# A change to a kernel

A Trainium2 kernel in Tile. Each change is traced through the code before it is run; then its result is given, and at the end why.

## The inputs

From the reference program:

~~~python
D_MODEL = 1024
BATCH = 1
SEQ = 512
DEPTH = 1
PLE_DIM = 256
RMS_EPS = 1e-6
ROPE_THETA = 10000.0
RET_HEADS = 8
RET_DK = D_MODEL // RET_HEADS
RET_DV = 2 * RET_DK
RET_CHUNK = 128
RET_QK_W = RET_HEADS * RET_DK
RET_V_W = RET_HEADS * RET_DV
NSA_HEADS = 16
NSA_GROUPS = 2
NSA_HPG = NSA_HEADS // NSA_GROUPS
NSA_DH = 64
NSA_Q_W = NSA_HEADS * NSA_DH
NSA_KV_W = NSA_GROUPS * NSA_DH
NSA_GATE_W = 3 * NSA_HEADS
CMP_LEN = 32
CMP_STRIDE = 16
CMP_HIDDEN = 256
SEL_BLOCK = 64
SEL_TOPN = 8
WINDOW = 512
NSA_QBLOCK = 64
FORCE_SCORE = 1e6
NEG_INF = -1e30
MLP_HIDDEN = 4 * D_MODEL
IN_SPLITS = [RET_QK_W, RET_QK_W, RET_V_W, RET_V_W, NSA_Q_W] + [NSA_KV_W] * 6 + [NSA_GATE_W]
D_IN = sum(IN_SPLITS)
kernel_name = "hybrid_retention_nsa_gated_block"
_drawn_inputs = setup_inputs
def setup_inputs(seed: int = 0) -> dict:
    key = jax.random.key(seed)
    ks = jax.random.split(key, 24)
    nrm = lambda k, shape, fan_in: jax.random.normal(k, shape, jnp.float32) * (fan_in ** -0.5)
    gain = lambda k, shape: 1.0 + 0.02 * jax.random.normal(k, shape, jnp.float32)
    L = DEPTH
    offs = jax.random.randint(ks[2], (BATCH, 1), 0, 1024, dtype=jnp.int32)
    return {
        "x": jax.random.normal(ks[0], (BATCH, SEQ, D_MODEL), jnp.float32),
        "p": jax.random.normal(ks[1], (DEPTH, BATCH, SEQ, PLE_DIM), jnp.float32),
        "positions": offs + jnp.arange(SEQ, dtype=jnp.int32)[None, :],
        "norm_mix_g": gain(ks[3], (L, D_MODEL)),
        "w_in": nrm(ks[4], (L, D_MODEL, D_IN), D_MODEL),
        "ret_gn_g": gain(ks[5], (L, RET_V_W)),
        "w_ret_o": nrm(ks[6], (L, RET_V_W, D_MODEL), RET_V_W),
        "cmp_pe_k": 0.1 * jax.random.normal(ks[7], (L, CMP_LEN, NSA_DH), jnp.float32),
        "cmp_k_w1": nrm(ks[8], (L, CMP_LEN * NSA_DH, CMP_HIDDEN), CMP_LEN * NSA_DH),
        "cmp_k_w2": nrm(ks[9], (L, CMP_HIDDEN, NSA_DH), CMP_HIDDEN),
        "cmp_pe_v": 0.1 * jax.random.normal(ks[10], (L, CMP_LEN, NSA_DH), jnp.float32),
        "cmp_v_w1": nrm(ks[11], (L, CMP_LEN * NSA_DH, CMP_HIDDEN), CMP_LEN * NSA_DH),
        "cmp_v_w2": nrm(ks[12], (L, CMP_HIDDEN, NSA_DH), CMP_HIDDEN),
        "w_nsa_o": nrm(ks[13], (L, NSA_Q_W, D_MODEL), NSA_Q_W),
        "w_merge_gate": nrm(ks[14], (L, D_MODEL, 2 * D_MODEL), D_MODEL),
        "w_out": nrm(ks[15], (L, D_MODEL, D_MODEL), D_MODEL),
        "norm_mlp_g": gain(ks[16], (L, D_MODEL)),
        "w_mlp_up": nrm(ks[17], (L, D_MODEL, MLP_HIDDEN), D_MODEL),
        "w_mlp_down": nrm(ks[18], (L, MLP_HIDDEN, D_MODEL), MLP_HIDDEN),
        "norm_ple_g": gain(ks[19], (L, D_MODEL)),
        "w_ple_gate": nrm(ks[20], (L, D_MODEL, D_MODEL), D_MODEL),
        "w_ple_proj": nrm(ks[21], (L, PLE_DIM, D_MODEL), PLE_DIM),
        "norm_final_g": gain(ks[22], (D_MODEL,)),
    }
def setup_inputs(seed=0):
    import zlib
    import numpy as np
    out = dict(_drawn_inputs(seed))
    spreads = {}
    factors = {'norm_mix_g': 4.362,
     'ret_gn_g': 8.0,
     'cmp_pe_k': 22.559,
     'cmp_pe_v': 30.16,
     'norm_mlp_g': 12.611,
     'norm_ple_g': 200.0,
     'norm_final_g': 22.487,
     'w_ple_gate': 21.688,
     'p': 8.0,
     'w_ple_proj': 8.0}
    for name, (base, spread) in spreads.items():
        noise = np.random.default_rng([zlib.crc32(name.encode()), seed]).standard_normal(out[name].shape)
        drawn = base * np.exp(spread * noise) if base else spread * noise
        out[name] = __import__('jax').numpy.asarray(drawn.astype(out[name].dtype))
    for name, factor in factors.items():
        out[name] = (out[name] * factor).astype(out[name].dtype)
    return out
~~~

## The kernel

This version passes the check below. Parts that the changes do not touch are left out, as marked.

~~~python
from contextlib import ExitStack
import numpy as np
import concourse.bass as bass
import concourse.tile as tile
from concourse import mybir
F32 = mybir.dt.float32
F32R = mybir.dt.float32r
I32 = mybir.dt.int32
AF = mybir.ActivationFunctionType
ALU = mybir.AluOpType
AX = mybir.AxisListType
PSUM = bass.MemoryType.PSUM
# ... lines 13 to 42 left out
class Item:
    def __init__(self, cost, pe=None, post=None, parts=(), look=None, apart=False):
        self.cost, self.pe, self.post, self.parts = cost, pe, post, tuple(parts)
        self.apart = apart
        self.look = (4 - len(self.parts) if self.parts else 0) if look is None else look
def weave(a, b):
# ... lines 49 to 51 left out
    while a or b:
        if not b or (a and ca / ta <= cb / tb):
            ca += a[0].cost
            out.append(a.pop(0))
        else:
            cb += b[0].cost
            out.append(b.pop(0))
    return out
class Op:
    def __init__(self, eng, cost, fn, deps=(), prio=0.0, take=(), give=()):
        self.eng, self.cost, self.fn, self.deps, self.prio = eng, cost, fn, [d for d in deps if d], prio
        self.take, self.give = tuple(take), tuple(give)
        self.end = None
def arrange(ops, rings):
# ... lines 66 to 68 left out
    slot, out = {}, []
    ops = list(ops)
    while ops:
        best = None
        for i, op in enumerate(ops):
# ... lines 74 to 81 left out
            for tag in op.take:
# ... lines 83 to 91 left out
        op = ops.pop(i)
        op.end = free[op.eng] = t + op.cost
        for tag in op.take:
# ... lines 95 to 103 left out
def _layer_kernel(ctx, tc, a, out):
# ... lines 105 to 114 left out
    def close(*names):
        for n in names:
            open_pools.pop(n).__exit__(None, None, None)
    const = open_("const", bufs=1)
    wp = open_("wp", bufs=2)
    sm = open_("sm", bufs=2)
# ... lines 121 to 163 left out
    def run(items):
        for it in items:
            order.extend(it.parts)
# ... lines 167 to 170 left out
        for it in items:
# ... lines 172 to 185 left out
            if it.pe and it.cost > 0.25:
                for fn in [deferred.pop(0) for _ in range(len(deferred))]:
# ... lines 188 to 190 left out
    def mm3(ps, sh, sl, mh, ml, first, last):
        pe.matmul(ps, sh, mh, start=first, stop=False)
        pe.matmul(ps, sh, ml, start=False, stop=False)
        pe.matmul(ps, sl, mh, start=False, stop=last)
# ... lines 195 to 237 left out
    def parts(pool_, t, tag, name, late=False, **kw):
# ... lines 239 to 242 left out
        if late:
# ... lines 244 to 275 left out
    items = []
    add = items.append
# ... lines 278 to 418 left out
        add(Item(0, None, lambda k=k: make_h(k + 2) if k + 2 <= KT else None))
# ... lines 420 to 477 left out
    items += [vc[0], table_n[1], vc[1], Item(0, lambda: close("nw", "a0"))]
    items += dense("t", [Piece(a["w_nsa"][0])], hs, post_kc)
    items += dense("d", [Piece(a["w_nsa"][2])], hs, post_key(0))
    items += dense("v", [Piece(a["w_nsa"][3])], hs, post_key(1))
# ... lines 482 to 554 left out
    def rope_ret(h, which):
        def post(ps):
# ... lines 557 to 564 left out
            R[h][which] = parts(rw, t1, "r" + which, "r" + which, late=True)
# ... lines 566 to 605 left out
    def head_core(h):
# ... lines 607 to 609 left out
        def inner(m2):
# ... lines 611 to 617 left out
            def post():
                for i in range(2):
# ... lines 620 to 623 left out
                    r["in"].append(parts(P_["rw"], t[:, :n], f"in{mb}", "in", late=True))
# ... lines 625 to 645 left out
            on = r["on"] = P_["rw"].tile([P, NQ, 256], F32, tag="on", name="on")
# ... lines 647 to 683 left out
    def mixed(dense_items, core_items, at=(2, 3, 5, 8)):
        o, core, n = [], dict(zip(at, core_items)), 0
        for it in dense_items:
            o.append(it)
            if it.cost > 2:
                n += 1
                if n in core:
                    o.append(core.pop(n))
        return o + list(core.values())
    d0 = head_dense(0)
    items.append(Item(0, ret_start))
# ... lines 695 to 697 left out
    for it in d0:
        add(it)
        if it.cost > 2:
            if steps:
                items += steps.pop(0)
# ... lines 703 to 708 left out
    for h in range(1, NH):
# ... lines 710 to 715 left out
        items += its
        if h % 2 == 0:
            items += ret_out(h // 2 - 1)
# ... lines 719 to 742 left out
    items += mixed(sum((q_items(i, "dv"[i % 2]) for i in range(3)), []), head_core(NH - 1), (2, 3, 4, 6))
    add(Item(0, lambda: close("rw")))
    items += weave(q_items(3, "t"), ret_out(3))
# ... lines 746 to 752 left out
    class Unit:
# ... lines 754 to 854 left out
        def out(self, i):
            kb, br = self.blocks[i]
            w = T["vcat"][:, br, self.g, kb, :]
            hi, lo = self.pt.pop(i)
# ... lines 859 to 869 left out
        def ops(self, index, q_ready, before):
# ... lines 871 to 879 left out
            for j in range(4):
                first = j == 0
                s.append(op("pe", cols / 1200 + 0.11 + 0.85 * (first and qt == 3), lambda j=j: self.scores(j), q_ready + s[-1:],
                            take=["s"] + [tag] * first + ["t"] * (first and qt == 3)))
# ... lines 884 to 891 left out
            tc_ = op("pe", 0.44, self.turn_c, [gated, before], take=["t"])
            hc = op("act", 0.48, self.high_c, [tc_], take=["pch"])
            lc = op("dve", 0.6, self.low_c, [hc], give=[("t", tc_)])
            last = op("pe", 0.22, self.out_c, [lc], take=["v"], give=[("pch", hc)])
            first, t = last, tc_
            for i in range(nb):
                t = op("pe", 0.44, lambda i=i: self.turn(i), [scale[i], t], take=["t"], give=[(tag, s[0])] * (i == nb - 1))
                hi = op("act", 0.48, lambda i=i: self.high(i), [t], take=["pth"])
                lo = op("dve", 0.6, lambda i=i: self.low(i), [hi], take=["ptl"], give=[("t", t)])
                last = op("pe", 0.43, lambda i=i: self.out(i), [lo, last], give=[("pth", hi), ("ptl", lo)])
            low = op("act", 0.48, self.take_low, [last], take=["ol"])
            op("dve", 0.67, self.take_sum, [low], give=[("ol", low), ("v", first)])
            return out, s, t
    def fill_ops(p, prio, post):
# ... lines 906 to 910 left out
        raw = op("dma", 3.5, None, take=["raw"])
        his, los = [], []
        for i in range(2):
            his.append(op("act", 0.52, lambda i=i: split_part(p, i, False), [raw], take=["hi"], prio=prio - 2))
            los.append(op(("pool", "dve")[i], (1.23, 0.6)[i], lambda i=i: split_part(p, i, True, (pool, dve)[i]), his[-1:] + los[-1:], take=["lo"], give=[("raw", raw)] * i, prio=prio - 2))
        last = None
        for k, it in enumerate(dense("d", [p], hs, lambda ps: st.update(ps=ps), 8)):
            i = k // 4
            last = op("pe", 0.65, it, [los[i], last], take=["d"] * (k == 0), give=[("hi", his[i]), ("lo", los[i])] * (k % 4 == 3))
            if k == 0:
                first = last
        post(op, lambda: st["ps"], last, first)
        return out
    def gate_ret(n, prio):
        o = lambda: T["o_ret"][:, n, :]
        def post(op, ps, last, first):
            th = op("act", 0.48, lambda: act.activation(ps(), ps(), AF.Tanh, scale=0.5), [last])
# ... lines 928 to 930 left out
    def gate_nsa(n, prio):
# ... lines 932 to 934 left out
        def post(op, ps, last, first):
            op("act", 0.48, lambda: tanh(ps), [last], give=[("d", first)])
# ... lines 937 to 939 left out
    def q_fill(i, prio):
        quad, pr = i // 2, i % 2
        def post(op, ps, last, first):
            rope, hi, lo = q_rope(quad, pr, ps)
            r = op("dve", 2.0, rope, [last], take=["nr"], give=[("d", first)])
            x = op("pool", 1.25, None, [r])
            h = op("act", 1.04, hi, [x], take=["q"] * (pr == 0))
# ... lines 947 to 953 left out
    for quad in (0, 1):
        q_taken[quad] = Op("dma", 0.0, None, take=["q"])
    ops = [q_taken[0], q_taken[1]] + sum(fill, [])
    scored, turned = {}, None
    for i, u in enumerate(units):
        mine, s_, turned = u.ops(i, q_done[u.quad], turned)
        ops += mine
        scored.setdefault(u.quad, []).extend(s_)
    for quad, s_ in scored.items():
# ... lines 963 to 1003 left out
    for q, it in enumerate(gate_items(3) + gate_items(3 + 1)):
        items += [it, Item(0, None, lambda q=q: nsa_parts(q))]
    for n in range(KT):
        items += merge_items(n)
        if n + 3 + 2 < KT:
            items += gate_items(n + 3 + 2)
# ... lines 1010 to 1030 left out
    for n in range(KT):
# ... lines 1032 to 1038 left out
        items += dense(next_bank(), [Piece(a["w_out"][n])], (lambda: ms, KT), post_x)
# ... lines 1040 to 1071 left out
        T["x2t"] = fp.tile([P, NQ, D], F32, name="x2t")
        T["ss2"] = fp.tile([P, NQ, 3], F32, name="ss2")
        open_("hid", bufs=1, side="right")
    def load_pp():
        sp.dma_start(T["ppf"], pp_dram)
        sp.dma_start(T["gf"], a["norm_final_g"].broadcast_to([P, D]))
    add(Item(0, mlp_start))
    items += ups[0] + [token_rstd(("acc1",), "n1")] + ups[1] + [bc, Item(0, None, posts[0]), Item(0, None, posts[1])]
    items += sum(ups[2:], [])
    items += sum((down(0, n) for n in range(KT)), [])
    add(Item(0, load_pp))
    items += sum((up(1, i) for i in range(16)), [])
    items += sum((down(1, n) for n in range(KT)), [])
    def ple_start():
        close("hid")
        open_("fw", bufs=1, side="right")
        for p in w_pg[1]:
            issue(p)
    add(Item(0, ple_start))
    def turn_x(t, f2):
        f = slice(f2 * S, (f2 + 1) * S)
        def go():
            T["xt"] = bank("t")
            for k in range(4):
                pe.transpose(T["xt"][:, k * P : (k + 1) * P], T["x1"][4 * f2 + k][:, t * P : (t + 1) * P], ident)
        return Item(0.44, go, lambda: dve.tensor_tensor(T["x2t"][:, t, f], T["xt"], T["ppf"][:, t, f], op=ALU.add))
    def rhalf():
        T["rh"] = sm.tile([P, NQ], F32, tag="rh", name="rh")
        dve.tensor_scalar_mul(T["rh"], T["n2"], 0.5)
    pw = {}
    def finish(t, c0, c1, ps, col):
        f = slice(c0, c1)
        x = lambda: T["x2t"][:, t, f]
        st = {}
        def gate_():
            st["th"] = P_["ew"].tile([P, S], F32, tag="t1", name="pth")
            act.activation(st["th"][:, : c1 - c0], ps(), AF.Tanh, scale=T["rh"][:, t : t + 1])
        def take():
            th = st["th"][:, : c1 - c0]
            dve.tensor_tensor(th, th, T["ppf"][:, t, f], op=ALU.mult)
            dve.tensor_tensor(x(), x(), th, op=ALU.add)
        def square():
            sq = P_["ew"].tile([P, S], F32, tag="sq", name="sq")
            act.activation(sq[:, : c1 - c0], x(), AF.Square, accum_out=T["ss2"][:, t, col : col + 1])
            pool.tensor_tensor(x(), x(), T["gf"][:, f], op=ALU.mult)
        return gate_, take, square
    def deliver(t, cols):
        st = {}
        def factors():
            ss = T["ss2"][:, t, :]
            v = sm.tile([P, 1], F32, tag="fv", name="fv")
            dve.tensor_scalar(v, ss[:, 0:1], 1.0 / D, EPS, op0=ALU.mult, op1=ALU.add)
            for c in range(1, cols):
                dve.scalar_tensor_tensor(v, ss[:, c : c + 1], 1.0 / D, v, op0=ALU.mult, op1=ALU.add)
            st["r"] = rsqrt(v, 1, "fn", pool if t < NQ - 2 else dve)
        def scaled():
            r = st["r"]
            o = P_["ew"].tile([P, D], F32, tag="o", name="o")
            act.activation(o[:, 0:S], T["x2t"][:, t, 0:S], AF.Copy, scale=r[:, 0:1])
            dve.tensor_scalar_mul(o[:, S:], T["x2t"][:, t, S:], r[:, 0:1])
            for i in range(2):
                sp.dma_start(out[t * P : (t + 1) * P, i * S : (i + 1) * S], o[:, i * S : (i + 1) * S])
        return factors, scaled
    w_pg = [[Piece(a["w_ple_gate"][nh, c], keep="fw" if nh else None, mark=c) for c in range(4)] for nh in range(2)]
    def ple(nh, t, k, ps, c0=0, c1=S):
        kk = k % 2
        w = w_pg[nh][k // 2].cols(kk * S + c0, kk * S + c1)
        mm3(ps[:, : c1 - c0], T["gx"][k][0][:, t * P : (t + 1) * P], T["gx"][k][1][:, t * P : (t + 1) * P], *w, k == 0, k == KT - 1)
    first = []
    for k in range(KT):
        for t in range(NQ):
            def go(k=k, t=t):
                if k == t == 0:
                    for i, x in enumerate(("d", "v", "s", "s")):
                        pw[0, i] = bank(x)
                ple(0, t, k, pw[0, t])
            first.append(Item(0.65, go, None, [(w_pg[0][k // 2], k % 2)] if t == 0 else ()))
            if k > 1 and t % 2:
                first.append(Item(0.0, None, lambda i=2 * (k - 2) + t // 2: split_part(w_pg[1][i // 2], i % 2, True, pool)) if 2 * (k - 2) + t // 2 < 8 else Item(0))
    turns = [turn_x(t, f2) for f2 in range(2) for t in range(NQ)]
# ... lines 1152 to 1161 stand in the diff
        finished(finish(t, 0, S, lambda t=t: pw[0, t], 0))
    banks = iter("ttdvs")
    for t in range(NQ):
        for c0, c1 in ([(0, S)] if t < NQ - 1 else [(0, S // 2), (S // 2, S)]):
            for k2 in range(4):
                def go(t=t, c0=c0, c1=c1, k2=k2):
                    if k2 == 0:
                        pw[1, t, c0] = bank(next(banks))
                    for k in (2 * k2, 2 * k2 + 1):
                        ple(1, t, k, pw[1, t, c0], c0, c1)
                add(Item(1.3, go))
                for _ in range(2):
                    if behind:
# ... lines 1175 to 1181 stand in the diff
    k, n = w.shape
    return w.reshape(k // D, KT, P, n // P, P).transpose(0, 3, 2, 1, 4).reshape(k // D, n // P, P, KT * P)
def _wide(w, n, kt):
    k, m = w.shape
    return w.reshape(k // (P * kt), kt, P, m // n, n).transpose(3, 0, 2, 1, 4).reshape(m // n, k // (P * kt), P, kt * n)
def _constants():
    c = np.zeros((P, C_COLS), np.float32)
    i = np.arange(P)
    c[:, C_ID : C_ID + P] = np.eye(P)
    causal = np.where(i[None, :] <= i[:, None], 0.0, NEG).astype(np.float32)
    n = np.arange(32)
    for qt in range(NQ):
        seen = 16 * n[None, :] + 31 <= (qt * P + i)[:, None]
        c[:, C_CADD + 32 * qt : C_CADD + 32 * qt + 32] = np.where(seen, 0.0, NEG)
        if qt == 0:
            c[:, C_C01 : C_C01 + 32] = seen
    def inv(dim):
        e = np.arange(0, dim, 2, dtype=np.float32) / np.float32(dim)
        return (10000.0 ** -(e.astype(np.float64))).astype(np.float32)
    c[:, C_INVR] = inv(128)[i % 64]
    c[:, C_SGNR] = 1.0
    c[:, C_SGNR + 1] = -1.0
    c[:, C_INVN] = inv(64)[(i % 64) // 32 * 16 + i % 16]
    c[:, C_SGNN] = c[:, C_SGNN + 1] = np.where(i % 32 < 16, -1.0, 1.0)
    m = np.arange(P)[:, None]
    j = np.arange(S)[None, :]
    decay = np.stack([np.where(j >= m, (1.0 - 2.0 ** (-5.0 - h)) ** np.maximum(j - m, 0), 0.0) * 128**-0.5 for h in range(NH)])
    return c, np.concatenate([causal, causal], 1), decay.astype(np.float32)
def layout(x, p, positions, norm_mix_g, w_in, ret_gn_g, w_ret_o, cmp_pe_k, cmp_k_w1, cmp_k_w2, cmp_pe_v, cmp_v_w1, cmp_v_w2,
           w_nsa_o, w_merge_gate, w_out, norm_mlp_g, w_mlp_up, w_mlp_down, norm_ple_g, w_ple_gate, w_ple_proj, norm_final_g):
    c, mask, decay = _constants()
    w = w_in[0]
    col = np.cumsum([0, 1024, 1024, 2048, 2048, 1024] + [128] * 6 + [48])
    rq, rk, rv, rg, nq, kc, vc, ksl, vsl, kw, vw, ng = (w[:, s:e] for s, e in zip(col[:-1], col[1:]))
    perm = np.concatenate([np.arange(0, 16), np.arange(32, 48), np.arange(16, 32), np.arange(48, 64)])
    def rot(v):
        return v.reshape(D, -1, 64)[:, :, perm].reshape(D, -1)
    def cols(v):
        return v.reshape(-1, P).T
    def w1(v, pm):
        return v.reshape(16, 2, 64, 256)[:, :, pm, :].reshape(16, P, 256).reshape(4, 4, P, 256).transpose(0, 2, 1, 3).reshape(4, P, 1024)
    def pe_(v, pm):
        return v.reshape(16, 2, 64)[:, :, pm].reshape(16, P).T
    def w2(v):
        return np.concatenate([v, v], 1).reshape(2, P, P).transpose(1, 0, 2)
    ident = np.arange(64)
    rqk = np.stack([_tiles(rq)[0], _tiles(rk)[0]], 1)
    rgt = _tiles(rg)[0].reshape(NH, 2, P, 1024)
    return {
        "consts": c,
        "mask": mask,
        "decay": decay,
        "gains": np.concatenate([cols(norm_mix_g[0]), cols(norm_mlp_g[0]), cols(norm_ple_g[0]), cols(ret_gn_g[0])], 1),
        "positions": positions.reshape(1, S),
        "xT": x[0].T.reshape(KT, P, S).transpose(1, 0, 2),
        "pT": p[0, 0].T.reshape(2, P, S).transpose(1, 0, 2),
        "w_ple_proj": _wide(w_ple_proj[0], S, 2)[:, 0],
        "w_ret_qkg": np.concatenate([rqk, rgt], 1),
        "w_ret_v": _wide(rv, 256, 4),
        "w_ret_o": w_ret_o[0].reshape(4, 4, P, 4, 2, P).transpose(0, 3, 2, 4, 1, 5).reshape(4, 4, P, 1024),
        "w_nsa": _tiles(np.concatenate([rot(kc), vc, rot(ksl), rot(kw), rot(nq)], 1))[0],
        "w_nvg": np.concatenate([vsl, vw, ng], 1).reshape(KT, P, 304).transpose(1, 0, 2),
        "cmp_pe": np.stack([pe_(cmp_pe_k[0], perm), pe_(cmp_pe_v[0], ident)], 1),
        "cmp_w1": np.stack([w1(cmp_k_w1[0], perm), w1(cmp_v_w1[0], ident)]),
        "cmp_w2": np.stack([w2(cmp_k_w2[0][:, perm]), w2(cmp_v_w2[0])], 1),
        "w_nsa_o": _tiles(w_nsa_o[0])[0],
        "w_merge_gate": _tiles(w_merge_gate[0])[0],
        "w_out": _tiles(w_out[0])[0],
        "w_mlp_up": _tiles(w_mlp_up[0])[0],
        "w_mlp_down": _tiles(w_mlp_down[0]).reshape(2, 2, KT, P, 1024).transpose(0, 2, 1, 3, 4),
        "w_ple_gate": _wide(w_ple_gate[0], S, 2),
        "norm_final_g": norm_final_g.reshape(1, D),
    }
def kernel(**inputs):
    import concourse.bacc as bacc
    from concourse.bass_utils import run_bass_kernel_spmd
    nc = bacc.Bacc("TRN2", target_bir_lowering=False, num_devices=1)
    arrays, aps = {}, {}
    for name, v in layout(**{k: np.asarray(v) for k, v in inputs.items()}).items():
        v = np.ascontiguousarray(v)
# ... lines 1262 to 1268 left out
~~~

## The check

Each version is built for the chip and then run in the instruction-level simulator with its race detector on. The run must end, and the outputs must be finite and agree with the reference within bounds. A version can fail by a data race, a semaphore race, a deadlock, NaN or inf, wrong values, a read of memory that it has not written, or a refusal by the build. The simulator fills memory that was never written with NaN and refuses most reads of bytes that still belong to an earlier tile. Tile gives a tile its slot at its first write; tiles of one tag take their slots in the order in which the code first writes them, while other ready work may be reordered; a deadlock over slots is found when the kernel is built. The race detector takes semaphore waits and drains, with what follows from them, as order. Queue order serves between TensorE's matmuls and transposes, except in the row-tile case below; on another engine it does not order a compute instruction's write after an earlier compute instruction's read, whatever the distance. It also counts as data races, when nothing orders them, two engines on one PSUM bank and 32-partition quadrant, reads included; two matmuls from different row tiles of one tiling mode into one bank and quadrant; and two Pool instructions in which different Q7 cores both read or both write the same 16 partitions, the cores being counted from each operand's start partition. A wait on an engine's compute instruction covers its earlier compute instructions. Most reads of SBUF or PSUM bytes last written under another tensor's name are refused, padding included.

## Change 1, to the kernel above

~~~diff
--- before.py
+++ after.py
@@ -1152,10 +1152,10 @@
     items += weave(first[:16], turns[:4])
     items += [token_rstd(("acc2",), "n2"), Item(0, None, rhalf)]
     items += weave(first[16:], turns[4:])
-    behind, late, last = [], [], [(), ()]
+    behind, late, last = [], [], [(), (), ()]
     def finished(steps, ends=()):
         gate_, take, square = steps
-        behind.extend([gate_] + late + [take, *last.pop(0)])
+        behind.extend([gate_, *last.pop(0)] + late + [take])
         late[:] = [square, *ends[:1]]
         last.append(ends[1:])
     for t in range(NQ):
@@ -1175,7 +1175,7 @@
                         add(Item(0, None, behind.pop(0)))
             ends = deliver(t, 2 + (t == NQ - 1)) if c1 == S else ()
             finished(finish(t, S + c0, S + c1, lambda t=t, c0=c0, n=c1 - c0: pw[1, t, c0][:, :n], 1 + (c0 > 0)), ends)
-    items += [Item(0, None, f) for f in [*behind, late[0], *last[0], late[1], *last[1]]]
+    items += [Item(0, None, f) for f in [*behind, late[0], *last[0], late[1], *last[2]]]
     run(items)
     close("fw", "fp", "ew", "xp", "psp", "dram", "sm", "wp", "const")
 def _tiles(w):
~~~

### Trace

1. Hunk by hunk.
 - `last` starts with three empty tuples instead of two.
 - In `finished`, the popped `scaled` moves from after `take` to directly after `gate_`, ahead of `late` (`square`, then `factors`).
 - The closing list takes `*last[2]` instead of `*last[1]`.
 - Touched: emission order of `scaled`, hence tags `o` (ew), `fn` and `fv` (sm), buffers `x2t`, `ss2` and the `out` DMAs. No shape or PSUM tag changes.

2. Is every `scaled` still emitted exactly once? `finished` is called nine times: four with `ends=()`, then t0, t1, t2 with ends, t3 columns 0:256 with `()`, and t3 columns 256:512 with ends. The length of `last` stays 3, so call n pops the entry of call n-3.
 - Calls 1 to 3 pop the initial tuples and calls 4 to 7 pop the empty entries of calls 1 to 4.
 - Call 8 pops scaled0 and call 9 pops scaled1.
 - Left over: `[(scaled2,), (), (scaled3,)]`.
 - The tail emits square9, `*last[0]` = scaled2, `late[1]` = factors3, `*last[2]` = scaled3.
 
 The skipped `last[1]` belongs to call 8 and is empty. All four row blocks are delivered, and no index is out of range.

3. Does each `scaled` follow its own `factors` and both `square` calls? The late lists give this emission:
 - call 6: gate6, square5, factors0, take6
 - call 7: gate7, square6, factors1, take7
 - call 8: gate8, scaled0, square7, factors2, take8
 - call 9: gate9, scaled1, square8, take9
 - tail: square9, scaled2, factors3, scaled3

 `st["r"]` for t0 is set in call 6 and read in call 8; t1 is set in call 7 and read in call 9; t2 is set in call 8 and read in the tail. The `T["gf"]` multiply for t2's second half is in square7, before scaled2. For t3 the multiplies are in square4, square8 and square9, all before scaled3. Each reader sees finished bytes, as before.

4. Does factors2 read complete sums? It needs `ss2[:, 2, 0:2]`: column 0 from square3 and column 1 from square7, directly ahead of it. factors3 needs three columns, from square4, square8 and square9. The `late` order is kept, so these values are unchanged.

5. Could the longer life of `r` overrun `sm`, opened with `bufs=2`? If the result sits in tag `fn`, r0 is written in call 6 and r1 in call 7. The third result comes in factors2, but scaled0, the last reader of r0, is emitted before it in call 8. The fourth comes in factors3, after scaled1 and scaled2. At each `factors` at most one older result still awaits a reader. The earlier order also held r0 across factors1 and r1 across factors2, so any scratch inside `rsqrt`, whose lines are left out, faces no greater maximum. `*last.pop(0)` placed ahead of `late` is what keeps this true.

6. Can tag `o` close a slot cycle? The `o` tiles are still written in order 0, 1, 2, 3, each followed immediately by its two `sp.dma_start` reads. A later first write waits only on readers emitted before it, whatever the `ew` buffer count. For `t1`, `take` of call n-1 still precedes `gate_` of call n. `sq` is used and finished within `square`. No reader falls behind the write that would need its slot.

7. Does the pacing of `behind` shift a gate past its PSUM bank's reuse? The four initial calls give 2+3+3+3 = 11 entries, as before. Block t0 pops 8, through take3. Then 3+3 entries remain and t1 empties them; call 6 adds 4 for t2; call 7 adds 4 (formerly 5) for t3's first half; call 8 adds 5 for its second. Each block allows 8 pops. Gates for `pw[0, 0]` through `pw[0, 2]` are queued during t0, and for `pw[0, 3]` at the start of t1. They precede the new `d`, `v` and `s` tiles of t2 and t3. `gate_` remains first in each group, so no bank is held longer.

8. Do new neighbours race? scaled0 now stands next to square7 and scaled1 next to square8, and scaled2 stands after square9 instead of before it. They touch `x2t[:, 0]` against `[:, 2]`, `[:, 1]` against `[:, 3]`, and `[:, 2]` against `[:, 3]`: disjoint bytes. The ACT read, DVE read and Pool write of one row block keep their order and Tile supplies the waits. Operands and engines are unchanged, all in SBUF.

9. Weighing: the riskiest access is the write of the third `r` in factors2, closed by scaled0 being emitted ahead of it. The tail index is closed by the nine-call count. Nothing printed points to a fault, so the forecast is that the version passes.

Verdict before the run: it passes the check (chance of passing: 96 in 100).

### Result

The version passed the check.

## Why change 1 passed

A near version deadlocked:

~~~text
DeadlockException: Deadlock detected!
Tile rs_y_11563 (needed by I-11566, InstTensorScalarPtr from kernel.py::222) is waiting for a slot of tag 'fny' of pool 'sm' (bufs=2); all of that tag's slots are held by rs_y_11463, rs_y_11513.
If the tiles on a line above must be live at the same time, raise bufs= for their tag or give some of them another tag.
  line 1265, in kernel: with tile.TileContext(nc) as tc:
~~~

From that version to this one:

~~~diff
--- before.py
+++ after.py
@@ -1156,5 +1156,5 @@
     def finished(steps, ends=()):
         gate_, take, square = steps
-        behind.extend([gate_] + late + [take, *last.pop(0)])
+        behind.extend([gate_, *last.pop(0)] + late + [take])
         late[:] = [square, *ends[:1]]
         last.append(ends[1:])
~~~

With three initial tuples in `last`, `scaled` for block t is popped three calls after its `deliver`. That delay could put three `rsqrt` results in use over a two-slot tag. Call 8 is the tight place: it queues factors2 while r0 and r1 exist. In this version `behind.extend([gate_, *last.pop(0)] + late + [take])` emits gate8, scaled0, square7, factors2, take8. The ACT and DVE reads of r0 therefore precede the third result's first write, and only r1 still awaits its reader. Before factors3, both scaled1 and scaled2 have been emitted.

The near version kept the same delay but queued `[gate_] + late + [take, *last.pop(0)]`: factors2 came before scaled0. The third result needed r0's slot, whose reader stood later in program order. The message matches: `rs_y_11563` waits for tag `fny` of pool `sm` with `bufs=2`, held by two earlier `rs_y` tiles. These are likely the results for blocks 2, 0 and 1. The message does not name the blocks, and the `rsqrt` body is left out. The deciding rule, a slot stays taken until its last reader, is likely: it fits the check's slot rules and the message, which do not state it. The failed build gave no program.

The tail is also right: `last` ends as scaled2, empty, scaled3, so `*last[0]` and `*last[2]` deliver both.

On a chip. No chip run of this version is shown, and a pass in the simulator leaves that open.

The trace in hindsight. The forecast was right. Step 5 decided it, with step 2 supplying the three-call delay. Step 5 placed the result in tag `fn` only conditionally, because the `rsqrt` lines are left out; the near version's message prints the tag as `fny`, with two slots. The recounts hold: nine calls, 11 entries from the first four, five in call 8, at most one older result awaiting a reader at each `factors`. The pass settles the open doubt about `rsqrt` scratch for this order.

To carry over. When a change delays the consumer of a rotating tile by one more call, count the results still unread at each new first write against `bufs`, and check whether the delayed reader is emitted before or after that write.
